# RG-LRU software pipeline through the u and ga projections: gate, root, split and residue steps rescheduled on SP, ACT, DVE and PE

A Trainium2 kernel in raw Bass, reviewed for correctness before it was run.

## The reference

~~~python
import math
import jax, jax.numpy as jnp
from jax import lax
import numpy as np
D_MODEL = 1024
BATCH = 1
SEQ = 512
DEPTH = 1
DEC_BATCH = 8
DEC_SEQ = 8
PAST_LEN = 4096
PAGE_SIZE = 128
N_META = 16
D_LRU = 1024
LRU_BLOCKS = 16
LRU_BW = D_LRU // LRU_BLOCKS
LRU_CONV = 4
LRU_C = 8.0
ML_HEADS = 4
D_ML = 1024
ML_DH = D_ML // ML_HEADS
MLSTM_CHUNK = 64
D_FF = 2816
FFN_CONV = 3
N_IN = D_LRU + 4 * D_ML + 2 * ML_HEADS + 2 * D_MODEL
EPS = 1e-6
kernel_name = "hawk_mlstm_parallel_gated_convffn_step"
def rms_norm(x, g):
    xf = x.astype(jnp.float32)
    out = xf * lax.rsqrt(jnp.mean(xf * xf, axis=-1, keepdims=True) + EPS)
    return (out * g.astype(jnp.float32)).astype(x.dtype)
def causal_dwconv(u, buf, w, b):
    L = u.shape[1]
    W = w.shape[0]
    full = jnp.concatenate([buf.astype(u.dtype), u], axis=1)
    out = b + sum(full[:, j:j + L] * w[j] for j in range(W))
    return out, full[:, L:]
def rg_lru(x, h0, w_r, b_r, w_i, b_i, lam):
    B, L, C = x.shape
    xb = x.reshape(B, L, LRU_BLOCKS, LRU_BW)
    r = jax.nn.sigmoid(jnp.einsum('blnc,ncd->blnd', xb, w_r).reshape(B, L, C) + b_r)
    i = jax.nn.sigmoid(jnp.einsum('blnc,ncd->blnd', xb, w_i).reshape(B, L, C) + b_i)
    log_a = -LRU_C * r.astype(jnp.float32) * jax.nn.softplus(-lam.astype(jnp.float32))
    a = jnp.exp(log_a)
    inp = jnp.sqrt(-jnp.expm1(2.0 * log_a)) * (i * x).astype(jnp.float32)
    def step(h, t):
        a_t, u_t = t
        h = a_t * h + u_t
        return h, h
    h_last, hs = lax.scan(step, h0.astype(jnp.float32),
                          (jnp.swapaxes(a, 0, 1), jnp.swapaxes(inp, 0, 1)))
    return jnp.swapaxes(hs, 0, 1).astype(x.dtype), h_last
def mlstm_chunk(carry, inp):
    C, n, m = carry
    q, k, v, ig, lf = inp
    L = q.shape[2]
    b = jnp.cumsum(lf, axis=-1)
    causal = jnp.tril(jnp.ones((L, L), dtype=bool))
    dmat = jnp.where(causal, b[..., :, None] - b[..., None, :] + ig[..., None, :], -jnp.inf)
    inter = b + m[..., None]
    m_t = jnp.maximum(jnp.max(dmat, axis=-1), inter)
    w = jnp.exp(dmat - m_t[..., None])
    s = jnp.einsum('bhtd,bhsd->bhts', q, k) * w
    e_int = jnp.exp(inter - m_t)
    num = jnp.einsum('bhts,bhsv->bhtv', s, v) + e_int[..., None] * jnp.einsum('bhtd,bhdv->bhtv', q, C)
    den = jnp.sum(s, axis=-1) + e_int * jnp.einsum('bhtd,bhd->bht', q, n)
    h = num / jnp.maximum(jnp.abs(den), jnp.exp(-m_t))[..., None]
    bL = b[..., -1]
    g = bL[..., None] - b + ig
    m_new = jnp.maximum(bL + m, jnp.max(g, axis=-1))
    decay = jnp.exp(bL + m - m_new)
    wk = jnp.exp(g - m_new[..., None])
    C_new = decay[..., None, None] * C + jnp.einsum('bhs,bhsd,bhsv->bhdv', wk, k, v)
    n_new = decay[..., None] * n + jnp.einsum('bhs,bhsd->bhd', wk, k)
    return (C_new, n_new, m_new), h
def mlstm_seq(q, k, v, ig, lf, C, n, m, lead):
    B, H, Ltot, _ = q.shape
    carry = (C, n, m)
    outs = []
    if lead > 0:
        carry, h0 = mlstm_chunk(carry, (q[:, :, :lead], k[:, :, :lead], v[:, :, :lead],
                                        ig[:, :, :lead], lf[:, :, :lead]))
        outs.append(h0)
    T = Ltot - lead
    cs = math.gcd(T, MLSTM_CHUNK)
    nc = T // cs
    def to_chunks(a):
        a = a[:, :, lead:]
        a = a.reshape(a.shape[:2] + (nc, cs) + a.shape[3:])
        return jnp.moveaxis(a, 2, 0)
    carry, hs = lax.scan(mlstm_chunk, carry,
                         (to_chunks(q), to_chunks(k), to_chunks(v), to_chunks(ig), to_chunks(lf)))
    hs = jnp.moveaxis(hs, 0, 2).reshape(B, H, T, v.shape[-1])
    outs.append(hs)
    return jnp.concatenate(outs, axis=2), carry
def conv_ffn(xn, buf, w_up, cw, cb, w_down):
    up = xn @ w_up
    upc, new_buf = causal_dwconv(up, buf, cw, cb)
    val, gate = jnp.split(upc, 2, axis=-1)
    return (jax.nn.gelu(gate) * val) @ w_down, new_buf
def block(x, lead, st, lp):
    lru_conv_buf, lru_h, C, n, m, ffn_buf = st
    sdt = lru_h.dtype
    B, L, _ = x.shape
    xn = rms_norm(x, lp['norm1_g'])
    z = xn @ lp['w_in'] + lp['b_in']
    sizes = [D_LRU, D_ML, D_ML, D_ML, D_ML, ML_HEADS, ML_HEADS, D_MODEL]
    u, q, k, v, o, ipre, fpre, ga, gb = jnp.split(z, np.cumsum(sizes).tolist(), axis=-1)
    uc, new_lru_conv = causal_dwconv(u, lru_conv_buf, lp['lru_conv_w'], lp['lru_conv_b'])
    ha, new_lru_h = rg_lru(uc, lru_h, lp['lru_w_r'], lp['lru_b_r'], lp['lru_w_i'], lp['lru_b_i'], lp['lru_lambda'])
    def heads(a):
        return a.reshape(B, L, ML_HEADS, ML_DH).transpose(0, 2, 1, 3).astype(jnp.float32)
    qh = heads(q) * (ML_DH ** -0.5)
    kh = heads(k)
    vh = heads(v)
    ig = ipre.astype(jnp.float32).transpose(0, 2, 1)
    lf = jax.nn.log_sigmoid(fpre.astype(jnp.float32)).transpose(0, 2, 1)
    hb, (Cn, nn_, mn) = mlstm_seq(qh, kh, vh, ig, lf, C.astype(jnp.float32), n.astype(jnp.float32),
                                  m.astype(jnp.float32), lead)
    hb = hb.transpose(0, 2, 1, 3)
    hb = hb * lax.rsqrt(jnp.mean(hb * hb, axis=-1, keepdims=True) + EPS)
    hb = (hb.reshape(B, L, D_ML) * lp['mlstm_head_g'].astype(jnp.float32)).astype(x.dtype) * jax.nn.sigmoid(o)
    merged = jax.nn.sigmoid(ga) * (ha @ lp['w_branch_a']) + jax.nn.sigmoid(gb) * (hb @ lp['w_branch_b'])
    x = x + merged @ lp['w_out']
    f, new_ffn = conv_ffn(rms_norm(x, lp['norm2_g']), ffn_buf, lp['w_up'], lp['ffn_conv_w'],
                          lp['ffn_conv_b'], lp['w_down'])
    x = x + f
    return x, (new_lru_conv.astype(sdt), new_lru_h.astype(sdt), Cn.astype(sdt), nn_.astype(sdt),
               mn.astype(sdt), new_ffn.astype(sdt))
def setup_inputs(seed: int = 0) -> dict:
    key = jax.random.key(seed)
    ks = jax.random.split(key, 32)
    def nrm(k, shape, s):
        return jax.random.normal(k, shape, jnp.float32) * s
    f_off = D_LRU + 4 * D_ML + ML_HEADS
    b_in = nrm(ks[11], (DEPTH, N_IN), 0.01)
    b_in = b_in.at[:, f_off:f_off + ML_HEADS].add(jnp.linspace(3.0, 6.0, ML_HEADS))
    a0 = jax.random.uniform(ks[18], (DEPTH, D_LRU), jnp.float32, minval=0.9, maxval=0.999)
    s0 = a0 ** (1.0 / LRU_C)
    lru_lambda = jnp.log(s0) - jnp.log1p(-s0)
    return {
        "x_prompt": nrm(ks[0], (BATCH, SEQ, D_MODEL), 1.0),
        "x_sample": nrm(ks[1], (DEC_BATCH, DEC_SEQ, D_MODEL), 1.0),
        "state_lru_conv": nrm(ks[2], (DEPTH, DEC_BATCH, LRU_CONV - 1, D_LRU), 1.0),
        "state_lru_h": nrm(ks[3], (DEPTH, DEC_BATCH, D_LRU), 0.5),
        "state_mlstm_C": nrm(ks[4], (DEPTH, DEC_BATCH, ML_HEADS, ML_DH, ML_DH), 0.05),
        "state_mlstm_n": nrm(ks[5], (DEPTH, DEC_BATCH, ML_HEADS, ML_DH), 0.05),
        "state_mlstm_m": nrm(ks[6], (DEPTH, DEC_BATCH, ML_HEADS), 1.0),
        "state_ffn_conv": nrm(ks[7], (DEPTH, DEC_BATCH, FFN_CONV - 1, 2 * D_FF), 1.0),
        "meta_tokens": nrm(ks[8], (N_META, D_MODEL), 1.0),
        "norm1_g": 1.0 + nrm(ks[9], (DEPTH, D_MODEL), 0.02),
        "w_in": nrm(ks[10], (DEPTH, D_MODEL, N_IN), D_MODEL ** -0.5),
        "b_in": b_in,
        "lru_conv_w": nrm(ks[12], (DEPTH, LRU_CONV, D_LRU), LRU_CONV ** -0.5),
        "lru_conv_b": nrm(ks[13], (DEPTH, D_LRU), 0.01),
        "lru_w_r": nrm(ks[14], (DEPTH, LRU_BLOCKS, LRU_BW, LRU_BW), LRU_BW ** -0.5),
        "lru_b_r": nrm(ks[15], (DEPTH, D_LRU), 0.01),
        "lru_w_i": nrm(ks[16], (DEPTH, LRU_BLOCKS, LRU_BW, LRU_BW), LRU_BW ** -0.5),
        "lru_b_i": nrm(ks[17], (DEPTH, D_LRU), 0.01),
        "lru_lambda": lru_lambda,
        "mlstm_head_g": 1.0 + nrm(ks[19], (DEPTH, D_ML), 0.02),
        "w_branch_a": nrm(ks[20], (DEPTH, D_LRU, D_MODEL), D_LRU ** -0.5),
        "w_branch_b": nrm(ks[21], (DEPTH, D_ML, D_MODEL), D_ML ** -0.5),
        "w_out": nrm(ks[22], (DEPTH, D_MODEL, D_MODEL), D_MODEL ** -0.5),
        "norm2_g": 1.0 + nrm(ks[23], (DEPTH, D_MODEL), 0.02),
        "w_up": nrm(ks[24], (DEPTH, D_MODEL, 2 * D_FF), D_MODEL ** -0.5),
        "ffn_conv_w": nrm(ks[25], (DEPTH, FFN_CONV, 2 * D_FF), FFN_CONV ** -0.5),
        "ffn_conv_b": nrm(ks[26], (DEPTH, 2 * D_FF), 0.01),
        "w_down": nrm(ks[27], (DEPTH, D_FF, D_MODEL), D_FF ** -0.5),
        "final_g": 1.0 + nrm(ks[28], (D_MODEL,), 0.02),
    }
def reference(x_prompt, x_sample, state_lru_conv, state_lru_h, state_mlstm_C, state_mlstm_n,
              state_mlstm_m, state_ffn_conv, meta_tokens, norm1_g, w_in, b_in, lru_conv_w, lru_conv_b,
              lru_w_r, lru_b_r, lru_w_i, lru_b_i, lru_lambda, mlstm_head_g, w_branch_a, w_branch_b,
              w_out, norm2_g, w_up, ffn_conv_w, ffn_conv_b, w_down, final_g):
    dt = x_prompt.dtype
    bp = x_prompt.shape[0]
    meta = jnp.broadcast_to(meta_tokens[None].astype(dt), (bp, N_META, D_MODEL))
    xp = jnp.concatenate([meta, x_prompt], axis=1)
    xs = x_sample
    new_p = []
    new_s = []
    for l in range(DEPTH):
        lp = {
            'norm1_g': norm1_g[l], 'w_in': w_in[l], 'b_in': b_in[l],
            'lru_conv_w': lru_conv_w[l], 'lru_conv_b': lru_conv_b[l],
            'lru_w_r': lru_w_r[l], 'lru_b_r': lru_b_r[l], 'lru_w_i': lru_w_i[l], 'lru_b_i': lru_b_i[l],
            'lru_lambda': lru_lambda[l], 'mlstm_head_g': mlstm_head_g[l],
            'w_branch_a': w_branch_a[l], 'w_branch_b': w_branch_b[l], 'w_out': w_out[l],
            'norm2_g': norm2_g[l], 'w_up': w_up[l], 'ffn_conv_w': ffn_conv_w[l],
            'ffn_conv_b': ffn_conv_b[l], 'w_down': w_down[l],
        }
        zero = (jnp.zeros((bp, LRU_CONV - 1, D_LRU), dt), jnp.zeros((bp, D_LRU), dt),
                jnp.zeros((bp, ML_HEADS, ML_DH, ML_DH), dt), jnp.zeros((bp, ML_HEADS, ML_DH), dt),
                jnp.zeros((bp, ML_HEADS), dt), jnp.zeros((bp, FFN_CONV - 1, 2 * D_FF), dt))
        xp, sp = block(xp, N_META, zero, lp)
        xs, ss = block(xs, 0, (state_lru_conv[l], state_lru_h[l], state_mlstm_C[l], state_mlstm_n[l],
                               state_mlstm_m[l], state_ffn_conv[l]), lp)
        new_p.append(sp)
        new_s.append(ss)
    def stk(lst, i):
        return jnp.stack([t[i] for t in lst], axis=0)
    y_prompt = rms_norm(xp[:, N_META:], final_g)
    y_sample = rms_norm(xs, final_g)
    return (y_prompt, y_sample,
            stk(new_p, 0), stk(new_p, 1), stk(new_p, 2), stk(new_p, 3), stk(new_p, 4), stk(new_p, 5),
            stk(new_s, 0), stk(new_s, 1), stk(new_s, 2), stk(new_s, 3), stk(new_s, 4), stk(new_s, 5))
_drawn_inputs = setup_inputs
def setup_inputs(seed=0):
    import zlib
    import numpy as np
    out = dict(_drawn_inputs(seed))
    spreads = {}
    factors = {'state_mlstm_n': 3.005,
     'lru_b_r': 23.396,
     'lru_b_i': 8.0,
     'mlstm_head_g': 8.0,
     'norm2_g': 2.866,
     'ffn_conv_b': 7.805,
     'final_g': 7.474}
    for name, (base, spread) in spreads.items():
        noise = np.random.default_rng([zlib.crc32(name.encode()), seed]).standard_normal(out[name].shape)
        drawn = base * np.exp(spread * noise) if base else spread * noise
        out[name] = __import__('jax').numpy.asarray(drawn.astype(out[name].dtype))
    for name, factor in factors.items():
        out[name] = (out[name] * factor).astype(out[name].dtype)
    return out
~~~

## The kernel before

This version passed the check below.

Parts that the change does not touch are left out, as marked.

~~~python
import numpy as np
import concourse.bass as bass
from concourse import mybir
from contextlib import ExitStack
F32 = mybir.dt.float32
F32R = mybir.dt.float32r
ALU = mybir.AluOpType
ACT = mybir.ActivationFunctionType
ds = bass.ds
D = 1024
P = 128
KT = D // P
SEQ, META = 512, 16
TP = SEQ + META
NB, LS = 8, 8
T = TP + NB * LS
HALF = T // 2
TT = -(-T // P)
LAST = T - (TT - 1) * P
TAIL = LAST - NB * LS
NS = NB + 1
HEADS, DH = 4, 256
LW, FW = 4, 3
FF = 2816
UPT = 2 * FF // P
HK = FF // P // 2
BW = 64
EPS = 1e-6
LRU_C = 8.0
LSE_TERMS = 8
NEG = -1.0e30
COL_I = D + 4 * D
COL_F = COL_I + HEADS
COL_GA = COL_F + HEADS
COL_GB = COL_GA + D
C_N1, C_N2, C_BIN, C_BGA, C_BGB, C_CW, C_CB, C_BR, C_BI = 0, 8, 16, 56, 64, 72, 104, 112, 120
C_LAM, C_HG, C_H0 = 128, 136, 144
C_NS, C_FCB = 256, 320
C_FCW = (384, 384 + UPT, 512)
C_LC = (640, 768)
C_FC = 896
NROW = 15
ROWS = [128, 80, 108, 88, 44, 96, 96] + [88] * 8
B_GATE, B_U, B_GA, B_WA, B_HEAD = 0, 1, 9, 17, 25
B_GB = B_HEAD + 8 * HEADS
B_WB = B_GB + 8
B_OUT = B_WB + 8
B_FFN = B_OUT + 8
B_HALF = 2 * HK + 8
B_END = B_FFN + 2 * B_HALF
T_COLS = 0
T_XN = 4
T_GATE = T_XN + 8
T_U = T_GATE + 1
T_GA = T_U + 8
T_LC = T_GA + 8
T_WA = T_LC + 2
T_HEAD0 = T_WA + 8
T_PRE0 = T_HEAD0 + 8
T_HEAD = T_PRE0 + 5
HT = 14
T_NOUT = T_HEAD + HT * HEADS - 5
T_WB = T_NOUT + 1
T_OUT = T_WB + 8
T_FFN = T_OUT + 8
T_FIN = T_FFN + 2 * B_HALF
FC = -(-UPT // KT)
TB = 4 * T
SLOT = 4 * HK * P
class Chain:
# ... lines 71 to 78 left out
    def link(self, ins):
        self(ins)
        self.wait()
    def loop(self, first, last, per, body):
        start = self.n
        with self.eng.Fori(first, last) as i:
# ... lines 85 to 91 left out
def hybrid_layer(nc, a, o):
    w_in, b_in = a["w_in"][0], a["b_in"][0]
    ctx = ExitStack()
    with ctx:
# ... lines 96 to 98 left out
        def sem(name):
            return ctx.enter_context(nc.semaphore(name))
# ... lines 101 to 123 left out
        UW = LW - 1 + T
# ... lines 125 to 129 left out
        SB = 6 * TB + 10240
# ... lines 131 to 165 left out
        FP = FW - 1 + T
# ... lines 167 to 193 left out
        ring = ctx.enter_context(nc.psum_tensor("ring", [P, 2, 2, 512], F32))
        bank = ctx.enter_context(nc.psum_tensor("bank", [P, 4, 512], F32))
# ... lines 196 to 198 left out
        bz = bank[:, 3]
        def rt(s, rows_=slice(0, P)):
            return ring[rows_, s, :, 0:HALF]
        def bank2(s):
            return bank[:, 2 * s:2 * s + 2].rearrange("p h t -> p (h t)")
        def h2(ap):
            return ap.rearrange("p (h t) -> p h t", h=2)
        def h2o(ap):
            return ap.rearrange("p o (h t) -> p (o h) t", h=2)
        w_loaded = [sem("w_loaded0"), sem("w_loaded1")]
# ... lines 209 to 253 left out
        def _(sp):
            def kview(w, kt_):
                return w.rearrange("(k p) m -> p k m", p=P)
            def load(b, slot, src, c0, k0=0, kn=KT):
                sp.dma_start(stage[:, slot, 0:kn * P].rearrange("p (k m) -> p k m", m=P),
                             src.rearrange("(k p) m -> p k m", p=P)[:, k0:k0 + kn, c0]
                             ).then_inc(w_loaded[slot], 16)
            def stream(b0, src, c0):
                def pair(i):
                    for j in range(2):
# ... lines 264 to 268 left out
            xp, xs, meta = a["x_prompt"][0], a["x_sample"].rearrange("b l d -> (b l) d"), a["meta_tokens"]
            def load_x(dst, sems):
                sp.dma_start(dst[0:META, 0], meta).then_inc(sems[0], 16)
                sp.dma_start(dst[META:P, 0], xp[0:P - META]).then_inc(sems[0], 16)
                for i in range(1, TT - 1):
                    sp.dma_start(dst[:, i], xp[P * i - META:P * i - META + P]).then_inc(sems[i], 16)
                sp.dma_start(dst[0:TAIL, TT - 1], xp[SEQ - TAIL:SEQ]).then_inc(sems[TT - 1], 16)
                sp.dma_start(dst[TAIL:LAST, TT - 1], xs).then_inc(sems[TT - 1], 16)
            load_x(x_tok, x_in)
            def aview(ap):
# ... lines 279 to 290 left out
            g0 = stage[:, 0, 0:D].rearrange("p (k m) -> p k m", m=P)
            for c0, at in ((COL_I, 0), (COL_F, 32)):
                sp.dma_start(g0[:, :, at:at + HEADS],
                             w_in.rearrange("(k p) m -> p k m", p=P)[:, :, c0:c0 + HEADS]
                             ).then_inc(w_loaded[0], 16)
            load(1, 1, w_in, slice(0, P))
            params(((2, 0, a["state_mlstm_n"][0].rearrange("b h (i c) -> (b h i) c", c=P)),
                    (2, 64, aview(a["ffn_conv_b"][0])),
                    (3, 0, a["ffn_conv_w"][0, 0:2].rearrange("j (f c) -> (j f) c", c=P)),
                    (4, 0, aview(a["ffn_conv_w"][0, 2])),
                    (5, 0, a["state_lru_conv"][0, 0:4].rearrange("b j (f c) -> (b j f) c", c=P)),
                    (6, 0, a["state_lru_conv"][0, 4:8].rearrange("b j (f c) -> (b j f) c", c=P))))
            sp.dma_start(rows[0:2 * UPT, 7:7 + NB],
                         a["state_ffn_conv"][0].rearrange("b j (f c) -> (j f) b c", c=P)).then_inc(rows_in, 16)
            sp.wait_ge(const_done, 2)
            sp.dma_start(gbias[:, 0:1], b_in[COL_I:COL_F].rearrange("(h o) -> h o", o=1)).then_inc(gate_rows_in, 16)
            sp.dma_start(gbias[:, 1:2], b_in[COL_F:COL_GA].rearrange("(h o) -> h o", o=1)).then_inc(gate_rows_in, 16)
            with nc.allow_non_contiguous_dma(reason="32 single values"):
                sp.dma_start(mst, a["state_mlstm_m"][0].rearrange("b h -> h b")).then_inc(gate_rows_in, 16)
            sp.wait_ge(w_lo, 1)
            load(2, 0, w_in, slice(P, 2 * P))
            def lru_load(p):
                for g, w in enumerate((a["lru_w_r"][0], a["lru_w_i"][0])):
                    for hf in range(2):
                        sp.dma_start(bd[BW * hf:BW * hf + BW, g, BW * hf:BW * hf + BW],
                                     w[ds(2 * p + hf, 1)].rearrange("o c d -> (o c) d")).then_inc(bd_in, 16)
            sp.wait_ge(bd_zero, 1)
            lru_load(0)
            def with_lru(b0, c0, i, p):
                for j in range(2):
                    b = b0 + 2 * i + j
                    sp.wait_ge(w_lo, b - 1)
                    load(b, (b0 + j) % 2, w_in, ds(c0 + 256 * i + 128 * j, P))
                sp.wait_ge(lru_ps, p)
                lru_load(p)
            with sp.Fori(1, 4) as i:
                with_lru(B_U, 0, i, i)
            with sp.Fori(0, 4) as i:
                with_lru(B_GA, COL_GA, i, i + 4)
            stream(B_WA, a["w_branch_a"][0], 0)
            sp.wait_ge(tile_evicted, T_LC + 2)
            sp.dma_start(o["p_lru_conv"][0, 0], conv_out[0:3, :]).then_inc(lru_out, 16)
            sp.dma_start(o["s_lru_conv"][0].rearrange("b j c -> (b j) c"), conv_out[3:27, :]).then_inc(lru_out, 16)
            sp.dma_start(o["p_lru_h"].rearrange("l b (f c) -> (l b f) c", c=P), h_out[0:8, :]).then_inc(lru_out, 16)
            sp.dma_start(o["s_lru_h"].rearrange("l b (f c) -> (l b f) c", c=P), h_out[8:72, :]).then_inc(lru_out, 16)
            def head_load(n):
                b = B_HEAD + n
                if n < 8 * HEADS:
                    h, part, j = n // 8, n % 8 // 2, n % 2
                    c0 = D * (1 + part) + DH * h + P * j
                else:
                    c0 = COL_GB + P * (n - 8 * HEADS)
                sp.wait_ge(w_lo, b - 1)
                load(b, b % 2, w_in, slice(c0, c0 + P))
            def c_load(n):
                if n >= 4:
                    sp.wait_ge(c_out[n % 4], 16 * (n // 4))
                sp.dma_start(cs[:, n % 4], a["state_mlstm_C"][0, n % NB, n // NB].rearrange("(i p) v -> p i v", p=P)
                             ).then_inc(c_in[n % 4], 16)
            def c_store(n):
                sp.wait_ge(z_evicted, 13 * (n // NB) + 5 + n % NB + 1)
                sp.dma_start(o["s_mlstm_C"][0, n % NB, n // NB].rearrange("(i p) v -> p i v", p=P), cs[:, n % 4]
# ... lines 353 to 453 left out
        def _(pool):
# ... lines 455 to 483 left out
            def lo(b, slot, n):
                pool.wait_ge(w_hi, b + 1)
                pool.tensor_tensor(wlo[:, slot, 0:n], stage[:, slot, 0:n], whi[:, slot, 0:n].bitcast(F32),
                                   ALU.subtract).then_inc(w_lo, 1)
            def los(b0, n, size):
                with pool.Fori(0, n // 2) as i:
                    for j in range(2):
# ... lines 491 to 498 left out
        def _(act):
            st = Chain(act, act_step)
            def hi(b, slot, n, t, loaded):
                act.wait_ge(w_loaded[slot], loaded)
                if t is not None:
                    act.wait_ge(tile_done, t)
                act.activation(whi[:, slot, 0:n], stage[:, slot, 0:n], ACT.Copy).then_inc(w_hi, 1)
            def loads_of(b):
                return 16 * (b // 2 + 1) + 16 * (1 - b % 2)
            def past():
                act.wait_ge(const_done, 1)
            def evict(t, out, in_, func, **kw_):
                act.wait_ge(tile_evicted, t)
                act.wait_ge(tile_done, t + 1)
                if not isinstance(t, int):
                    past()
                act.activation(out, in_, func, **kw_).then_inc(tile_evicted, 1)
            act.wait_ge(const_done, 1)
            for i in range(TT):
# ... lines 518 to 523 left out
                act.activation(rms[0:n, i:i + 1], ss[0:n, i:i + 1], ACT.Sqrt, scale=1.0 / D,
                               bias=eps[0:n]).then_inc(rms_done, 1)
            hi(0, 0, D, None, 32)
            hi(1, 1, D, None, 16)
            for g in range(4):
                act.wait_ge(tile_done, T_COLS + g + 1)
                ms = range(4 * g, min(4 * g + 4, NROW))
                for m in ms:
                    ins = act.activation(cols[:, P * m:P * m + ROWS[m]],
                                         wide[g % 2][:, P * (m % 4):P * (m % 4) + ROWS[m]], ACT.Copy)
                    if m < ms[-1]:
# ... lines 535 to 537 left out
            for f in range(8):
                t = T_XN + f
                act.wait_ge(tile_done, t + 1)
                act.activation(xh[:, f], wide[t % 2][:, 0:T], ACT.Copy, scale=cols[:, C_N1 + f:C_N1 + f + 1]
                               ).then_inc(xn_hi, 1)
            act.wait_ge(lam_abs, 1)
            act.activation(lam[0], lam[0], ACT.Exp, scale=-1.0).then_inc(lam_exp, 1)
            t = T_GATE
            act.wait_ge(gate_rows_in, 48)
            act.wait_ge(tile_done, t + 1)
            st(act.activation(h2(gs[:, 0, :]), bank[0:HEADS, 0:2, 0:HALF], ACT.Identity, bias=gbias[:, 0:1]))
            act.wait_ge(tile_evicted, t)
            act.activation(h2(gs[:, 1, :]), bank[32:32 + HEADS, 0:2, 0:HALF], ACT.Copy).then_inc(tile_evicted, 1)
            def lru_gates(p):
                act.wait_ge(lru_ps, p + 1)
                past()
                st(act.activation(h2(ri[:, 0]), bank[:, 0:2, 0:HALF], ACT.Sigmoid, bias=cols[:, ds(p + C_BR, 1)]))
                act.activation(h2(ri[:, 1]), bank[:, 2:4, 0:HALF], ACT.Sigmoid, bias=cols[:, ds(p + C_BI, 1)]
                               ).then_inc(lru_act, 1)
                st.wait()
                past()
                st(act.activation(th[:, :], ri[:, 0], ACT.Tanh, scale=negc[:, ds(p, 1)]))
                act.activation(flat(u[:, ds(p, 1), 0:T]), ri[:, 0], ACT.Exp, scale=negc[:, ds(p, 1)]
                               ).then_inc(lru_act, 1)
            def lru_root(p):
                act.wait_ge(lru_q, p + 1)
                act.activation(th[:, :], th[:, :], ACT.Sqrt, scale=-1.0).then_inc(lru_sq, 1)
            def lru_split(p):
                act.wait_ge(lru_h, p + 1)
                past()
                act.activation(flat(hh[:, ds(p, 1), :]), flat(uc[:, ds(p, 1), :]), ACT.Copy).then_inc(lru_hi, 1)
            def with_lru(b0, t0, i, p, dst, func, c0, split=True):
                for j in range(2):
                    b, t, f = b0 + 2 * i + j, t0 + 2 * i + j, 2 * i + j
                    hi(b + 1, (b0 + j + 1) % 2, D, t, 16 * i + loads_of(b0 + j + 1))
                    if j == 0 and split:
                        lru_split(p - 1)
                    if j == 1 and split:
                        lru_gates(p)
                        lru_root(p)
                    evict(t, h2o(dst(f)), rt((t0 + j) % 2), func, bias=cols[:, ds(f + c0, 1)])
                    if j == 1 and not split:
                        lru_gates(p)
                        lru_root(p)
            act.wait_ge(negc_ready, 1)
            u_of = lambda f: u[:, ds(f, 1), LW - 1:UW]
            with_lru(B_U, T_U, 0, 0, u_of, ACT.Identity, C_BIN, False)
            st.loop(1, 4, 2, lambda i: with_lru(B_U, T_U, i, i, u_of, ACT.Identity, C_BIN))
            st.loop(0, 4, 2, lambda i: with_lru(B_GA, T_GA, i, i + 4, lambda f: merged[:, ds(f, 1), :],
                                                ACT.Sigmoid, C_BGA))
            lru_split(7)
            evict(T_LC, conv_out[:, :], wide[T_LC % 2][0:27, :], ACT.Copy)
            evict(T_LC + 1, h_out[:, :], wide[(T_LC + 1) % 2][0:72, 0:P], ACT.Copy)
            with act.Fori(0, 4) as i:
                for j in range(2):
                    b, t = B_WA + 2 * i + j, T_WA + 2 * i + j
                    hi(b + 1, (B_WA + j + 1) % 2, D, t, 16 * i + loads_of(B_WA + j + 1))
            def project(n, t, between=None):
                b = B_HEAD + n
                hi(b + 1, (b + 1) % 2, D, t, loads_of(b + 1))
                if between:
                    between()
                h, part, j = n // 8, n % 8 // 2, n % 2
                s = h % 2
                if n >= 8 * HEADS:
                    jj = n - 8 * HEADS
                    if jj == 4:
                        act.wait_ge(head_done, HEADS - 1)
                    evict(t, h2(gbs[:, jj]), rt(t % 2), ACT.Sigmoid, bias=cols[:, C_BGB + jj:C_BGB + jj + 1])
                    return
                dst = (q[s], k[s], vf, so[s])[part]
                bias = cols[:, C_BIN + 8 * (part + 1) + 2 * h + j:][:, 0:1]
                if n % 8 == 6 and h >= 2:
                    act.wait_ge(head_done, h - 1)
                if part == 0:
                    evict(t, h2(dst[:, j]), rt(t % 2), ACT.Identity, scale=1.0 / 16, bias=qb[:, 2 * h + j:2 * h + j + 1])
                else:
                    evict(t, h2(dst[:, j]), rt(t % 2), ACT.Sigmoid if part == 3 else ACT.Identity, bias=bias)
            act.wait_ge(lru_out, 64)
            for n in range(8):
# ... lines 618 to 621 left out
            def prelude(h, t0):
                s = h % 2
                if h >= 2:
                    act.wait_ge(guard_used, h - 1)
                evict(t0, h2(ebcs[s][:, :]), rt(t0 % 2), ACT.Exp)
                evict(t0 + 1, h2(gbcs[s][:, :]), rt((t0 + 1) % 2), ACT.Exp, scale=-1.0)
                for m in range(3):
                    t = t0 + 2 + m
# ... lines 630 to 673 left out
            def wb_pair(i, residual):
                for j in range(2):
# ... lines 676 to 678 left out
                    past()
                    act.activation(flat(mh[:, ds(f, 1), :]), flat(merged[:, ds(f, 1), :]), ACT.Copy).then_inc(m_hi, 1)
                    for e in range(2 if residual else 0):
                        act.wait_ge(res_done, 2 * f - 8 + e + 1)
# ... lines 683 to 691 left out
            def out_pair(i):
                for j in range(2):
# ... lines 694 to 697 left out
                    act.activation(flat(xh[:, ds(f, 1), :]), flat(resid[:, ds(f, 1), :]), ACT.Copy,
                                   scale=cols[:, ds(f + C_N2, 1)]).then_inc(x2_hi, 1)
                    act.activation(xsq[:, j], flat(resid[:, ds(f, 1), :]), ACT.Square).then_inc(xsq_done, 1)
            with act.Fori(0, 4) as i:
                out_pair(i)
            act.wait_ge(ssum_part, 8)
            act.activation(h2(rbc[:, :]), bank[:, 0:2, 0:HALF], ACT.Sqrt, scale=1.0 / D, bias=eps).then_inc(frms, 1)
            for h in range(2):
                b0, t0 = B_FFN + B_HALF * h, T_FFN + B_HALF * h
                def activate(i):
# ... lines 708 to 713 left out
                    act.activation(flat(gh[:, ds(i, 1), :]), cv[:, 0], ACT.Copy).then_inc(g_hi, 1)
                def up_pair(i, first=False, last=False):
                    for j in range(2):
                        b, t = b0 + 2 * i + j, t0 + 2 * i + j
# ... lines 718 to 754 left out
        def _(dve):
# ... lines 756 to 782 left out
            L_ = cols[:, C_LAM:C_LAM + 8]
# ... lines 784 to 789 left out
            def conv(f, j):
                if True:
                    dve.wait_ge(tile_evicted, T_U + 1 + f)
                    uf, cf = u[:, ds(f, 1), :], uc[:, ds(f, 1), :]
                    w = [cols[:, ds(f + (C_CW + 8 * m), 1)] for m in range(LW)]
                    us = usamp[:, j]
                    for g in range(2):
                        hist = cols[:, C_LC[g]:C_LC[g] + 96].rearrange("p (b l f) -> p b l f", l=LW - 1, f=8)
                        st(cpy(us[:, 4 * g:4 * g + 4, 0:LW - 1],
                               hist[:, :, :, ds(f, 1)].rearrange("p b l o -> p b (l o)")))
                    st(cpy(us[:, :, LW - 1:], flat(uf)[:, LW - 1 + TP:UW].rearrange("p (b l) -> p b l", l=LS)))
                    ul = flat(ulast[:, ds(f, 1), :])
                    st(cpy(ul[:, 0:3], flat(uf)[:, TP:TP + 3]))
                    st(cpy(ul[:, 3:27].rearrange("p (b l) -> p b l", l=3),
                           flat(uf)[:, LW - 1 + TP:UW].rearrange("p (b l) -> p b l", l=LS)[:, :, LS - 3:]))
                    cP = flat(cf)[:, 0:TP]
                    cS = flat(cf)[:, TP:T].rearrange("p (b l) -> p b l", l=LS)
                    st(ts(cP, flat(uf)[:, 0:TP], w[0], cols[:, ds(f + C_CB, 1)], ALU.mult, ALU.add))
                    st.wait()
                    st(ts(cS, us[:, :, 0:LS], w[0], cols[:, ds(f + C_CB, 1)], ALU.mult, ALU.add))
                    for m in range(1, LW):
                        st(mul_add(cP, flat(uf)[:, m:m + TP], w[m], cP))
                        st.wait()
                        ins = mul_add(cS, us[:, :, m:m + LS], w[m], cS)
                        if m < LW - 1:
                            st(ins)
                        else:
                            ins.then_inc(conv_done, 1)
            sam = slice(TP, T)
            def first(ap):
                return ap[:, sam].rearrange("p (b l) -> p b l", l=LS)[:, :, 0]
            def lru_tile(p):
# ... lines 822 to 829 left out
                mul_add(th[:, :], ri[:, 0], 1.0, th[:, :], ALU.add, ALU.mult).then_inc(lru_q, 1)
            def lru_scan(p):
                a_, x = lru_tile(p)
                r_, i_ = ri[:, 0], ri[:, 1]
                dve.wait_ge(lru_sq, p + 1)
                st(tt(i_, i_, th[:, :], ALU.mult))
                h0 = cols[:, C_H0:C_H0 + 64].rearrange("p (b f) -> p b f", f=8)[:, :, ds(p, 1)].rearrange(
                    "p b o -> p (b o)")
                st(tt(r_[:, 0:NB], first(a_), h0, ALU.mult))
                st.wait()
                st(tt(first(i_), first(i_), r_[:, 0:NB], ALU.add))
                st(ts(first(a_), first(a_), 0.0, None, ALU.mult))
                st.wait()
                dve.tensor_tensor_scan(out=x, data0=a_, data1=i_, initial=0.0, op0=ALU.mult, op1=ALU.add
                                       ).then_inc(lru_h, 1)
                dve.wait_ge(lru_h, p + 1)
                st(cpy(hlast[:, :, ds(p, 1)].rearrange("p b o -> p (b o)"), flat(uc[:, ds(p, 1), TP - 1:T])[:, 0:65:LS]))
            def lru_lo(p):
                dve.wait_ge(lru_hi, p + 1)
                tt(flat(hl[:, ds(p, 1), :]), flat(uc[:, ds(p, 1), :]), flat(hh[:, ds(p, 1), :]).bitcast(F32),
                   ALU.subtract).then_inc(lru_lo_, 1)
            def u_pair(i, first_=False):
                conv(2 * i, 0)
                if first_:
                    conv(2 * i + 1, 1)
                    lru_square(i)
                else:
                    lru_lo(i - 1)
                    lru_square(i)
                    conv(2 * i + 1, 1)
                lru_scan(i)
            def ga_pair(i):
                lru_lo(i + 3)
                lru_square(i + 4)
                lru_scan(i + 4)
            st.wait()
            u_pair(0, True)
            st.loop(1, 4, 2 * 12 + 2 + 5, u_pair)
            st.loop(0, 4, 2 + 5, ga_pair)
            lru_lo(7)
            dve.wait_ge(tile_evicted, T_WA)
            with dve.Fori(0, 4) as i:
                for j in range(2):
                    f = 2 * i + j
                    dve.wait_ge(tile_done, T_WA + f + 1)
                    m_ = merged[:, ds(f, 1), :]
                    tt(h2o(m_), rt((T_WA + j) % 2), h2o(m_), ALU.mult).then_inc(tile_evicted, 1)
            ig, f_, yy, s3, s4, s5 = (gs[:, m, :] for m in range(6))
            st.link(ts(f_, f_, gbias[:, 1:2], None, ALU.add))
            mul_add(yy, f_, -1.0, f_, ALU.mult, ALU.max).then_inc(gate_abs, 1)
            dve.wait_ge(gate_exp, 1)
            log1p_exp(yy, s3, s4, s5)
            st.link(ts(yy, f_, 0.0, None, ALU.min))
            st.link(tt(f_, yy, s3, ALU.subtract))
            st.link(cpy(yy, f_))
            st.link(cpy(s3, ig))
            st.link(tt(first(s4), first(f_), mst, ALU.add))
            st.link(tt(first(s3), first(s4), first(ig), ALU.max))
            st.link(dve.memset(first(yy), NEG))
            M = s4
            st.link(dve.tensor_tensor_scan(out=M, data0=yy, data1=s3, initial=0.0, op0=ALU.add, op1=ALU.max))
            st.link(dve.memset(yy, 1.0))
            st.link(dve.memset(yy[:, 0:P * (TT - 1) + 1:P], 0.0))
            st.link(dve.memset(first(yy), 0.0))
            Bc = s3
            st.link(dve.tensor_tensor_scan(out=Bc, data0=yy, data1=f_, initial=0.0, op0=ALU.mult, op1=ALU.add))
            A = yy
# ... lines 897 to 910 left out
            def head_variance(h):
# ... lines 912 to 914 left out
                st.wait()
                mul_add(h2(hsq[:, 0]), rt(t % 2), 1.0 / DH, h2(den[:, :])).then_inc(tile_evicted, 1)
                dve.wait_ge(tile_evicted, t + 1)
                dve.memset(misc[:, 203:204], 0.0).then_inc(var_done, 1)
            def head_norm(h):
                for j in range(2):
                    gcol = cols[:, C_HG + 2 * h + j:C_HG + 2 * h + j + 1]
                    st(mul_add(hb[:, 2 * h + j], hb[:, 2 * h + j], gcol, so[h % 2][:, j], ALU.mult, ALU.mult))
                dve.wait_ge(root_done, h + 1)
# ... lines 924 to 926 left out
            for h in range(HEADS):
# ... lines 928 to 943 left out
                for c in range(TT):
                    n, L, c0 = 5 * h + c, P if c < 4 else LAST, P * c
                    X = bx[n % 2]
# ... lines 947 to 963 left out
                    def update(m):
                        dve.wait_ge(z_done, kap + m + 1)
                        Z = bz if (m % 2 == 0) else bx[(n + 1) % 2]
                        if m == 0:
                            C = cpr[:, :, :].rearrange("p i v -> p (i v)")
                        else:
                            nb = NB * h + m - 1
                            C = cs[:, nb % 4].rearrange("p i v -> p (i v)")
# ... lines 972 to 994 left out
                    elif c < 4:
                        dve.wait_ge(y_evicted, n)
                        mul_add(npr, npr, ebc[:, c0 + L - 1:c0 + L], by[:, 384:386]).then_inc(y_evicted, 1)
                    else:
                        dec = ebc[:, TP - 1:T:LS].rearrange("p (b o) -> p b o", o=1)
# ... lines 1000 to 1018 left out
            def wb_pair(i):
                for j in range(2):
# ... lines 1021 to 1023 left out
                    dve.wait_ge(tile_evicted, t)
                    tt(h2o(g_), rt((T_WB + j) % 2), h2o(g_), ALU.mult).then_inc(tile_evicted, 1)
                    dve.wait_ge(tile_evicted, t + 1)
                    tt(flat(m_), flat(m_), flat(g_), ALU.add).then_inc(m_done, 1)
# ... lines 1028 to 1036 left out
            def out_pair(i):
                for j in range(2):
                    f, t = 2 * i + j, T_OUT + 2 * i + j
                    r_ = resid[:, ds(f, 1), :]
                    dve.wait_ge(tile_done, t + 1)
                    tt(h2o(r_), rt((T_OUT + j) % 2), h2o(r_), ALU.add).then_inc(tile_evicted, 1)
                    dve.wait_ge(x2_hi, f + 1)
                    mul_add(flat(xl[:, ds(f, 1), :]), flat(r_), cols[:, ds(f + C_N2, 1)],
# ... lines 1045 to 1052 left out
            for h in range(2):
# ... lines 1054 to 1062 left out
                def up_pair(i, first=False):
                    if not first:
                        gated(i - 1)
                    for j in range(2):
                        t = t0 + 2 * i + j
                        ft = i + (HK * h + UPT // 2 * j)
                        U = up[:, j]
                        dve.wait_ge(tile_done, t + 1)
                        tt(h2(U[:, FW - 1:FP]), rt((t0 + j) % 2), h2(rbc[:, :]), ALU.mult).then_inc(tile_evicted, 1)
                        hist = cols[:, C_FC:C_FC + P * NB].rearrange("p (b c) -> p b c", c=P)
                        fs = fsamp[:, j]
# ... lines 1074 to 1102 left out
                with dve.Fori(0, 4) as i:
                    for j in range(2):
                        t = t1 + 2 * i + j
                        r_ = resid[:, ds(2 * i + j, 1), :]
                        dve.wait_ge(tile_done, t + 1)
                        tt(h2o(r_), rt((t1 + j) % 2), h2o(r_), ALU.add).then_inc(tile_evicted, 1)
            dve.wait_ge(fg_in, 16)
            for i in range(TT):
# ... lines 1111 to 1118 left out
        def _(pe):
            def begin(t):
                if not isinstance(t, int) or t >= 2:
                    pe.wait_ge(tile_evicted, t - 1)
            def split_product(out, slot, kn, xh_, xl_, wait_k=None, ks=None):
                for kk in ks or range(kn):
                    if wait_k:
                        wait_k(kk)
                    for m, (w, x) in enumerate(((whi, xh_), (whi, xl_), (wlo, xh_))):
                        for hf in range(2):
                            last = pe.matmul(out(hf), w[:, slot, kk * P:kk * P + P], x[:, kk, HALF * hf:HALF * hf + HALF],
                                             start=kk == 0 and m == 0, stop=kk == kn - 1 and m == 2)
                return last
            def gemm(b, t, bslot, tslot, kn, xh_, xl_, wait_k=None):
                pe.wait_ge(w_lo, b + 1)
                begin(t)
                split_product(lambda hf: ring[:, tslot, hf, 0:HALF], bslot, kn, xh_, xl_, wait_k).then_inc(tile_done, 1)
            pe.wait_ge(const_done, 2)
            pe.wait_ge(rows_in, 16 * 18)
# ... lines 1138 to 1144 left out
            pe.wait_ge(x_scaled, TT)
            def token_transposes(dst, f, src):
                for i in range(TT):
                    n = P if i < TT - 1 else LAST
                    last = pe.transpose(dst[:, P * i:P * i + n], src[0:n, i, P * f:P * f + P], ident[0:n, 0:n])
                return last
            def gate_step(kk):
                pe.wait_ge(tile_evicted, T_XN + kk + 1)
                return split_product(lambda hf: bank[:, hf, 0:HALF], 0, KT, xh, xl, ks=[kk])
            for f in range(8):
                begin(T_XN + f)
                token_transposes(wide[(T_XN + f) % 2], f, x_tok).then_inc(tile_done, 1)
                if f == 2:
                    pe.wait_ge(w_lo, 1)
                if f >= 2:
                    gate_step(f - 2)
            gate_step(6)
            gate_step(7).then_inc(tile_done, 1)
            def lru_gates(p):
                pe.wait_ge(conv_done, p + 1)
                pe.wait_ge(bd_in, 64 * (p + 1))
                if not isinstance(p, int):
                    pe.wait_ge(lru_act, 2 * p)
                for g in range(2):
                    for hf in range(2):
                        last = pe.matmul(bank[:, 2 * g + hf, 0:HALF], bd[:, g, :],
                                         flat(uc[:, ds(p, 1), HALF * hf:HALF * hf + HALF]), start=True, stop=True)
                last.then_inc(lru_ps, 1)
            def with_lru(b0, t0, i, p):
                for j in range(2):
                    gemm(b0 + 2 * i + j, t0 + 2 * i + j, (b0 + j) % 2, (t0 + j) % 2, KT, xh, xl)
                    if j == (1 if isinstance(i, int) else 0):
                        lru_gates(p)
            pe.wait_ge(tile_evicted, T_GATE + 1)
            with_lru(B_U, T_U, 0, 0)
            with pe.Fori(1, 4) as i:
                with_lru(B_U, T_U, i, i)
            with pe.Fori(0, 4) as i:
                with_lru(B_GA, T_GA, i, i + 4)
            pe.wait_ge(lru_lo_, 8)
            t = T_LC
            begin(t)
            for f in range(8):
                last = pe.transpose(wide[t % 2][0:27, P * f:P * f + P], ulast[:, f, :], ident[:, :])
            last.then_inc(tile_done, 1)
            begin(t + 1)
            pe.transpose(wide[(t + 1) % 2][0:72, 0:P], stage[:, 0, D + 224:D + 224 + 72], ident[:, :]).then_inc(tile_done, 1)
            with pe.Fori(0, 4) as i:
                for j in range(2):
                    gemm(B_WA + 2 * i + j, T_WA + 2 * i + j, (B_WA + j) % 2, (T_WA + j) % 2, KT, hh, hl)
            for n in range(8):
                gemm(B_HEAD + n, T_HEAD0 + n, (B_HEAD + n) % 2, (T_HEAD0 + n) % 2, KT, xh, xl)
            def fill(h, n, ks=range(KT)):
                b, t = B_HEAD + 8 * (h + 1) + n, fill_tile(h, n)
                if ks[0] == 0:
                    pe.wait_ge(w_lo, b + 1)
                    begin(t)
                last = split_product(lambda hf: ring[:, t % 2, hf, 0:HALF], b % 2, KT, xh, xl, ks=ks)
                if ks[-1] == KT - 1:
                    last.then_inc(tile_done, 1)
            def prelude(h, t0):
                s = h % 2
                for m, r0 in enumerate((64, 96)):
                    begin(t0 + m)
                    for hf in range(2):
                        last = pe.matmul(ring[:, (t0 + m) % 2, hf, 0:HALF], sel[r0:r0 + HEADS, h, :],
                                         gq[r0:r0 + HEADS, HALF * hf:HALF * hf + HALF], start=True, stop=True)
                    last.then_inc(tile_done, 1)
                for m in range(3):
                    t = t0 + 2 + m
                    begin(t)
                    for cc in range(2 if m < 2 else 1):
                        c = 2 * m + cc
                        L = P if c < 4 else LAST
# ... lines 1219 to 1225 left out
            for h in range(HEADS):
                s, t0 = h % 2, T_HEAD + HT * h
                mixed = (5, 6) if h + 1 < HEADS else (5,)
                def score(c):
                    n, L, c0 = 5 * h + c, P if c < 4 else LAST, P * c
                    X = bx[n % 2]
                    if n >= 2:
# ... lines 1233 to 1235 left out
                    for jj in range(2):
                        pe.matmul(X[0:L, 0:L], k[s][:, jj, c0:c0 + L], q[s][:, jj, c0:c0 + L], start=jj == 0, stop=jj == 1)
                    pe.matmul(X[0:L, P:P + L], sel[0:HEADS, h, 0:L], gq[0:HEADS, c0:c0 + L], start=True, stop=False
                              ).then_inc(arg_part, 1)
                    pe.wait_ge(arg_part, n + 1)
                    pe.matmul(X[0:L, P:P + L], gq[32:32 + HEADS, c0:c0 + L], sel[32:32 + HEADS, h, 0:L],
                              start=False, stop=True).then_inc(scores, 1)
                def values(c):
                    n, L, c0 = 5 * h + c, P if c < 4 else LAST, P * c
# ... lines 1245 to 1274 left out
                    def outer(m):
                        Z = bz if m % 2 == 0 else bx[(n + 1) % 2]
                        pe.wait_ge(kw_done, kap + m + 1)
                        if kap + m >= (2 if c == 4 else 1):
                            pe.wait_ge(z_evicted, kap + m - (1 if c == 4 and m > 1 else 0))
                        for ii in range(2):
                            lz = pe.matmul(Z[:, 256 * ii:256 * ii + 256], kw[(kap + m) % 2][0:L, P * ii:P * ii + P],
# ... lines 1282 to 1333 left out
            for f in range(8):
                t = T_WB + f
                gemm(B_WB + f, t, (B_WB + f) % 2, t % 2, KT, xh, xl,
                     (lambda kk: pe.wait_ge(hb_lo, kk + 1)) if f == 0 else None)
                if f == 4:
                    pe.wait_ge(x2_in, 16 * 7)
# ... lines 1340 to 1383 left out
_INS = ["x_prompt", "x_sample", "state_lru_conv", "state_lru_h", "state_mlstm_C", "state_mlstm_n",
# ... lines 1385 to 1387 left out
_OUTS = [("y_prompt", (1, SEQ, D)), ("y_sample", (NB, LS, D)),
# ... lines 1389 to 1392 left out
def kernel(**inputs):
# ... lines 1394 to 1397 left out
    for name in _INS:
        x = np.ascontiguousarray(inputs[name])
        arrays[f"in_{name}"] = x
        a[name] = nc.dram_tensor(f"in_{name}", x.shape, mybir.dt.from_np(x.dtype), kind="ExternalInput").ap()
    for name, shape in _OUTS:
        o[name] = nc.dram_tensor(f"out_{name}", shape, F32, kind="ExternalOutput").ap()
# ... lines 1404 to 1407 left out
~~~

## The change

The change moves the RG-LRU work of each channel tile to better places between the projection GEMMs. SP fetches the block-diagonal gate weights after the first weight block of a pair. PE issues the ga-phase gate matmuls ahead of the pair's GEMMs. ACT takes the high-part split later in the u phase, and within the same pair in the ga phase. DVE computes the low parts after the scan, so the gate/root/scan chain starts sooner and no split of tile 7 is left over after the ga loop.

~~~diff
--- before.py
+++ after.py
@@ -320,10 +320,11 @@
                 for j in range(2):
                     b = b0 + 2 * i + j
                     sp.wait_ge(w_lo, b - 1)
                     load(b, (b0 + j) % 2, w_in, ds(c0 + 256 * i + 128 * j, P))
-                sp.wait_ge(lru_ps, p)
-                lru_load(p)
+                    if j == 0:
+                        sp.wait_ge(lru_ps, p)
+                        lru_load(p)
             with sp.Fori(1, 4) as i:
                 with_lru(B_U, 0, i, i)
             with sp.Fori(0, 4) as i:
                 with_lru(B_GA, COL_GA, i, i + 4)
@@ -565,28 +566,37 @@
             def lru_split(p):
                 act.wait_ge(lru_h, p + 1)
                 past()
                 act.activation(flat(hh[:, ds(p, 1), :]), flat(uc[:, ds(p, 1), :]), ACT.Copy).then_inc(lru_hi, 1)
-            def with_lru(b0, t0, i, p, dst, func, c0, split=True):
+            def u_pair(i, first=False):
                 for j in range(2):
-                    b, t, f = b0 + 2 * i + j, t0 + 2 * i + j, 2 * i + j
-                    hi(b + 1, (b0 + j + 1) % 2, D, t, 16 * i + loads_of(b0 + j + 1))
-                    if j == 0 and split:
-                        lru_split(p - 1)
-                    if j == 1 and split:
-                        lru_gates(p)
-                        lru_root(p)
-                    evict(t, h2o(dst(f)), rt((t0 + j) % 2), func, bias=cols[:, ds(f + c0, 1)])
-                    if j == 1 and not split:
-                        lru_gates(p)
-                        lru_root(p)
+                    t, f = T_U + 2 * i + j, 2 * i + j
+                    hi(B_U + f + 1, (B_U + j + 1) % 2, D, t, 16 * i + loads_of(B_U + j + 1))
+                    if j == 1 and not first:
+                        lru_gates(i)
+                        lru_root(i)
+                        lru_split(i - 1)
+                    evict(t, h2o(u[:, ds(f, 1), LW - 1:UW]), rt((T_U + j) % 2), ACT.Identity,
+                          bias=cols[:, ds(f + C_BIN, 1)])
+                if first:
+                    lru_gates(i)
+                    lru_root(i)
+            def ga_pair(i):
+                for j in range(2):
+                    t, f = T_GA + 2 * i + j, 2 * i + j
+                    hi(B_GA + f + 1, (B_GA + j + 1) % 2, D, t, 16 * i + loads_of(B_GA + j + 1))
+                    if j == 0:
+                        lru_gates(i + 4)
+                        lru_root(i + 4)
+                    else:
+                        lru_split(i + 4)
+                    evict(t, h2o(merged[:, ds(f, 1), :]), rt((T_GA + j) % 2), ACT.Sigmoid,
+                          bias=cols[:, ds(f + C_BGA, 1)])
             act.wait_ge(negc_ready, 1)
-            u_of = lambda f: u[:, ds(f, 1), LW - 1:UW]
-            with_lru(B_U, T_U, 0, 0, u_of, ACT.Identity, C_BIN, False)
-            st.loop(1, 4, 2, lambda i: with_lru(B_U, T_U, i, i, u_of, ACT.Identity, C_BIN))
-            st.loop(0, 4, 2, lambda i: with_lru(B_GA, T_GA, i, i + 4, lambda f: merged[:, ds(f, 1), :],
-                                                ACT.Sigmoid, C_BGA))
-            lru_split(7)
+            u_pair(0, True)
+            st.loop(1, 4, 2, u_pair)
+            lru_split(3)
+            st.loop(0, 4, 2, ga_pair)
             evict(T_LC, conv_out[:, :], wide[T_LC % 2][0:27, :], ACT.Copy)
             evict(T_LC + 1, h_out[:, :], wide[(T_LC + 1) % 2][0:72, 0:P], ACT.Copy)
             with act.Fori(0, 4) as i:
                 for j in range(2):
@@ -853,21 +863,22 @@
                 if first_:
                     conv(2 * i + 1, 1)
                     lru_square(i)
                 else:
-                    lru_lo(i - 1)
                     lru_square(i)
                     conv(2 * i + 1, 1)
                 lru_scan(i)
+                if not first_:
+                    lru_lo(i - 1)
             def ga_pair(i):
-                lru_lo(i + 3)
                 lru_square(i + 4)
                 lru_scan(i + 4)
+                lru_lo(i + 4)
             st.wait()
             u_pair(0, True)
             st.loop(1, 4, 2 * 12 + 2 + 5, u_pair)
+            lru_lo(3)
             st.loop(0, 4, 2 + 5, ga_pair)
-            lru_lo(7)
             dve.wait_ge(tile_evicted, T_WA)
             with dve.Fori(0, 4) as i:
                 for j in range(2):
                     f = 2 * i + j
@@ -1169,19 +1180,21 @@
                     for hf in range(2):
                         last = pe.matmul(bank[:, 2 * g + hf, 0:HALF], bd[:, g, :],
                                          flat(uc[:, ds(p, 1), HALF * hf:HALF * hf + HALF]), start=True, stop=True)
                 last.then_inc(lru_ps, 1)
-            def with_lru(b0, t0, i, p):
+            def with_lru(b0, t0, i, p, at):
                 for j in range(2):
+                    if j == at:
+                        lru_gates(p)
                     gemm(b0 + 2 * i + j, t0 + 2 * i + j, (b0 + j) % 2, (t0 + j) % 2, KT, xh, xl)
-                    if j == (1 if isinstance(i, int) else 0):
-                        lru_gates(p)
+                if at == 2:
+                    lru_gates(p)
             pe.wait_ge(tile_evicted, T_GATE + 1)
-            with_lru(B_U, T_U, 0, 0)
+            with_lru(B_U, T_U, 0, 0, 2)
             with pe.Fori(1, 4) as i:
-                with_lru(B_U, T_U, i, i)
+                with_lru(B_U, T_U, i, i, 1)
             with pe.Fori(0, 4) as i:
-                with_lru(B_GA, T_GA, i, i + 4)
+                with_lru(B_GA, T_GA, i, i + 4, 0)
             pe.wait_ge(lru_lo_, 8)
             t = T_LC
             begin(t)
             for f in range(8):
~~~

## The check

The check is the build for the chip, then a run in the instruction-level simulator with its race detector on. The run must end, and the outputs must be finite and agree with the reference within bounds. The ways it can end:

A. it passes
B. a data race: two accesses to the same memory (SBUF, PSUM or DRAM) that nothing orders, a PSUM bank conflict among them
C. a semaphore race: a wait that different increments can meet, or an increment or clear that is not ordered with a wait and can change what the wait sees
D. deadlock or hang: instructions wait on each other for ever, whether the build finds the cycle, the simulator stops, or the run times out
E. NaN or inf turns up in an output or on the way
F. wrong values: finite, but they differ from the reference by more than the check allows
G. a read of memory that was never written or still holds another tile's data, or an access out of bounds
H. the build refuses the kernel: no space, an operand or instruction that the hardware rules do not allow, or a check of the builder such as low-precision accumulation
I. the chip stops the program with an error

## The review, before the run

**Scratch `ri` and `th`, the riskiest place.** Both are single buffers with no index by tile.
- ACT's `lru_gates(p)` writes `ri[:, 0]`, `ri[:, 1]` and `th`.
- DVE's `lru_scan(p)` reads and writes `i_`, reads `th`, uses `r_[:, 0:NB]` as scratch, and feeds `i_` to the scan as `data1`.
- Before `lru_gates(p+1)` may write, `lru_scan(p)` must therefore have finished. The signal for that is `lru_h`, and ACT waits on it only in `lru_split`.

In the old u loop, ACT ran `lru_split(p - 1)` at `j == 0` and `lru_gates(p)` at `j == 1`, so `lru_h >= p` came before the overwrite. The new `u_pair` runs `lru_gates(i)`, `lru_root(i)`, `lru_split(i - 1)`. The wait now comes after the writes.

Other edges from DVE to ACT's `lru_gates(i)`, taking i = 1:
- `lru_ps >= 2` comes from PE's gates(1), which wait for `conv_done >= 2`. Those increments are conv(0) and conv(1), both before `lru_square(0)` and `lru_scan(0)` in DVE's order.
- `bd_in >= 128` goes through SP, which waits only for `lru_ps >= 1`.
- PE's `lru_act >= 2` is ACT's own count.
- `lru_root(0)` waited for `lru_q >= 1`. That covers the square of tile 0, not its scan.
- `tile_done`, `tile_evicted` and `w_loaded` are driven by PE, ACT and SP in this phase. The visible part of Pool's `lo` waits only for `w_hi`.

Nothing orders `lru_scan(0)` before the sigmoid of tile 1 into `ri`. For i = 2, `conv_done >= 3` and `lru_q >= 2` stop at `lru_square(1)`, before `lru_scan(1)`. For i = 3, `lru_q >= 3` stops at `lru_square(2)`, again before the scan. The GEMM before the gates may be long enough that the accesses do not overlap in time and the values survive, but that is not an ordering.

**Same buffers in the ga phase.** `lru_split(3)` precedes the loop. Each `ga_pair` runs gates(i+4) at `j == 0` and split(i+4) at `j == 1`. The next gates follow a wait on `lru_h`. Safe.

**Deadlock.**
- u pair: ACT evicts tile 2i; DVE runs conv(2i) and the square after ACT's gates; ACT takes the root; split(i-1) needs an older scan; the second eviction frees conv(2i+1); then the scan; then lo(i-1). No cycle.
- ga pair: gates, square, root, scan, split, lo form a straight chain.
- SP: `lru_load(p)` waits for `lru_ps >= p`, given by PE one pair earlier. Delaying load(2+2i) behind it is harmless, because ACT needs that block only in its own pair i.
- PE: gates(i+4) before the pair's first GEMM needs lru_load(i+4), which follows load(9+2i) at `w_lo >= 8+2i`. Those blocks are split in earlier pairs.

**Counts.**
- ACT has two `st` increments per trip, matching `st.loop(..., 2, ...)`.
- DVE has 12 per conv, 2 in the square (by the loop's declared count) and 5 in the scan. `lru_lo` adds none, so 31 and 7 hold.
- `lru_hi` and `lru_lo_` each reach 8: tiles 0 to 2 in the u loop, 3 between the loops, 4 to 7 in ga. PE's `wait_ge(lru_lo_, 8)` is met.

**Other buffers.**
- `bd`: overwritten only after `lru_ps >= p`; read after `bd_in >= 64*(p+1)`. Safe.
- `bank`: PE rewrites after `lru_act >= 2*p`. Safe.
- `stage`, `whi`, `wlo`: slot parity and the `w_lo >= b - 1` and `tile_done >= t` guards are unchanged. Safe.
- `u[p]` overwritten by the Exp: conv(p) has finished through `conv_done`. Safe.
- `hh`, `hl`, `uc`: split waits for `lru_h`, lo for `lru_hi`. Safe.
- PSUM ring: `begin(t)` is unchanged; evictions stay in order.

Shapes, dtypes, biases and the arithmetic are unchanged. Every operand has the same form as before, so a build refusal is unlikely.

The least trust goes to `lru_gates(i)` ahead of `lru_split(i - 1)` in ACT's `u_pair`: a write after read, and write after write, on `ri`, and a write after read on `th`.

Chances: A 0.11, B 0.80, C 0.02, D 0.03, E 0.005, F 0.02, G 0.005, H 0.005, I 0.005.

Forecast: B

## The result

The version failed with a data race.

~~~text
RaceCondition: Single-core race (core 0)
WRITE(ri_68) without proper synchronization with prior op WRITE(ri_68) which is DVE instruction #70, but this WRITE is only synchronized with DVE instructions through #68.
Prior Instruction I-2199 : DVE TensorTensor out=[dt.float32@ri_68_set:[[1184, 128], [1, 8]]] in=[dt.float32@u_64_set+528:[[4760, 128], [8, 8]], dt.float32@cols_113_set+144:[[1920, 128], [8, 8]]] op=AluOpType.mult  update:S[dve_step]++1
Current Instruction I-1005 : ACT Activation out=[dt.float32@ri_68_set:[[1184, 128], [1, 592]]] in=[dt.float32@bank_set:[[2048, 128], [512, 2], [1, 296]], dt.float32@cols_113_set:R[Activation_tmp_1003][[1920, 128], [1, 1]], 1, 0] func=ActivationFunctionType.Sigmoid  update:S[act_step]++1
~~~

## The repair

A later version passed the same check. Against the failing version:

~~~diff
--- before.py
+++ after.py
@@ -544,18 +544,20 @@
             act.wait_ge(lam_abs, 1)
             act.activation(lam[0], lam[0], ACT.Exp, scale=-1.0).then_inc(lam_exp, 1)
             t = T_GATE
             act.wait_ge(gate_rows_in, 48)
             act.wait_ge(tile_done, t + 1)
             st(act.activation(h2(gs[:, 0, :]), bank[0:HEADS, 0:2, 0:HALF], ACT.Identity, bias=gbias[:, 0:1]))
             act.wait_ge(tile_evicted, t)
             act.activation(h2(gs[:, 1, :]), bank[32:32 + HEADS, 0:2, 0:HALF], ACT.Copy).then_inc(tile_evicted, 1)
             def lru_gates(p):
+                if not isinstance(p, int):
+                    act.wait_ge(lru_h, p)
                 act.wait_ge(lru_ps, p + 1)
                 past()
                 st(act.activation(h2(ri[:, 0]), bank[:, 0:2, 0:HALF], ACT.Sigmoid, bias=cols[:, ds(p + C_BR, 1)]))
                 act.activation(h2(ri[:, 1]), bank[:, 2:4, 0:HALF], ACT.Sigmoid, bias=cols[:, ds(p + C_BI, 1)]
                                ).then_inc(lru_act, 1)
                 st.wait()
                 past()
                 st(act.activation(th[:, :], ri[:, 0], ACT.Tanh, scale=negc[:, ds(p, 1)]))
                 act.activation(flat(u[:, ds(p, 1), 0:T]), ri[:, 0], ACT.Exp, scale=negc[:, ds(p, 1)]
~~~

## Why

**The fault.** `ri` and `th` carry no tile index, so every tile reuses them. `lru_gates(p)` on ACT overwrites both, and `lru_scan(p-1)` on DVE must have finished with them first. The scan itself raises `lru_h`, and in the printed code of the failing version ACT waits for it only in `lru_split`.

The old u loop ran `lru_split(p - 1)` at `j == 0` and the gates at `j == 1`. The new `u_pair` runs, at `j == 1`:

- `lru_gates(i)`
- `lru_root(i)`
- `lru_split(i - 1)`

The wait on `lru_h` therefore comes after the writes it used to protect.

**Reading the message.** The prior instruction reads `u_64_set+528` with step 8 and `cols_113_set+144`, and writes eight elements of `ri`.

- 528 is `TP` in the first tile's row of `u`, and 144 is `C_H0` plus tile 0. Both offsets are fixed, not held in a register.
- This is `st(tt(r_[:, 0:NB], first(a_), h0, ALU.mult))` of `lru_scan(0)`, from the unrolled `u_pair(0, True)`.

The current instruction is the Sigmoid from the first two banks into `ri[:, 0]`. Its bias comes through a register, so it belongs to a loop.

The trip can be counted out. `lru_split(0)` in trip i = 1 waits for `lru_h` at 1, which covers every use of `ri` and `th` in `lru_scan(0)`. Of the gates issued in a loop, only those of that same trip run before it, so the current instruction is in `lru_gates(1)`.

ACT is "only synchronized with DVE instructions through #68". Before `lru_gates(1)`, ACT's latest edge from DVE is `act.wait_ge(lru_q, p + 1)` in `lru_root(0)`. That semaphore is raised by the last operation of the square. If the numbering leaves waits out, this is #68, the product `i_ * th` is #69 and the write to `r_` is #70, which fits the message.

The path through PE is older: `lru_ps` at 2 needs `conv_done` at 2, and both convolutions precede `lru_square(0)`.

By the same reading, trips 2 and 3 lack the edge to scans 1 and 2. `ri[:, 1]` is exposed to the scan's reads and `th` to the read in `i_ * th`. The run reports only the one pair.

**The repair.** It adds two lines to `lru_gates`:

`if not isinstance(p, int):`
`act.wait_ge(lru_h, p)`

`lru_h` reaches p when the scan of tile p-1 completes. DVE executes `st.wait()` before that scan, after the operations that read `th` and use `r_` and `i_`. One wait therefore covers both halves of `ri` and `th`. Tile 0 has no predecessor, and the `isinstance` test skips it.

This is a cure: it adds the missing edge before the first write. It creates no cycle, since all that scan p-1 needs from ACT (gates, root, evictions and earlier splits) comes before `lru_gates(p)` in ACT's order. In the u loop it is the same threshold that `lru_split(i - 1)` asks for a few lines later. In the ga loop it is already met, because `lru_split(3)` precedes the loop and each trip splits its own tile before the next gates.

The moved `lru_load` on SP, the new `at` positions on PE and the moved `lru_lo` on DVE stay as they were in the version that passed. They are not the fault.

**Not settled.** Neither run shows whether the two accesses overlapped in simulated time, or whether values would have been wrong. Moving `lru_split(i - 1)` back ahead of the gates should also restore the edge; not run.

## On a chip

It could do harm on a chip: the Trainium skill's architecture page says the engines run in parallel and that unsynchronised access to the same memory is a real hazard. If ACT arrived early, the second sigmoid could replace gate values in `ri[:, 1]` that the scan of the previous tile still needs, or the late eight-column write to `r_` could damage the next tile's gate. Whether the timing ever lets them meet is not shown by anything here.

## The review in hindsight

The review named the fault, the buffers and the letter. The deciding step was to ask which semaphore reports the end of `lru_scan`, find that ACT waits on it only in `lru_split`, and compare the two orders: "The wait now comes after the writes."

It then closed the other routes with numbers for i = 1. `lru_ps >= 2` reaches back only to conv(1), and `lru_q >= 1` "covers the square of tile 0, not its scan". That limit fits the tool's "only synchronized with DVE instructions through #68".

It also listed `r_[:, 0:NB]` as scratch and so foresaw a write after write on `ri`, the kind of pair reported. It kept the possibility that the GEMM separates the accesses in time apart from the question of ordering. The passing repair leaves the moved loads as they were. Through the shared `lru_gates` it also puts the wait into the ga loop, where by the review's reading it is already met.

## What to carry to other kernels

When a step that contains a wait is moved later, list everything that wait protected, not only the step's own operands. Here the wait on `lru_h` inside `lru_split` was also the only guard against the previous tile's scan when the next tile's gates reuse `ri` and `th`. For each buffer without a tile index, find the last reader or writer of the previous tile on each engine and the wait that reports it, and check that this wait comes before the first overwrite. A semaphore raised midway through the other engine's sequence, as `lru_q` is, does not cover what follows it.
